# A change to a kernel

A Trainium2 kernel in Tile. Each change is traced through the code before it is run; then its result is given, and at the end why.

## The inputs

From the reference program:

~~~python
D_MODEL = 2048
BATCH = 1
SEQ = 256
DEPTH = 1
DEC_BATCH = 8
DEC_SEQ = 8
PAST_LEN = 2048
PAGE_SIZE = 128
MIX_WIDTH = D_MODEL
S5_WIDTH = MIX_WIDTH // 2
S5_GROUP = 16
S5_GROUPS = S5_WIDTH // S5_GROUP
S5_STATE = 64
HGRN_WIDTH = MIX_WIDTH - S5_WIDTH
HGRN_DK = 128
HGRN_DV = 128
HGRN_HEADS = HGRN_WIDTH // HGRN_DK
HGRN_CHUNK = 64
D_FF = 128 * ((8 * D_MODEL // 3 + 127) // 128)
IN_WIDTH = S5_WIDTH + 4 * HGRN_WIDTH
EPS = 1e-6
S5_DT_MIN = 1e-3
S5_DT_MAX = 1e-1
kernel_name = 'hymba_s5_hgrn2_macaron_decode_step'
_drawn_inputs = setup_inputs
def setup_inputs(seed: int = 0) -> dict:
    key = jax.random.key(seed)
    ks = jax.random.split(key, 32)
    f32 = jnp.float32
    nrm = lambda k, shape, s: jax.random.normal(k, shape, f32) * s
    G, N, Cg = S5_GROUPS, S5_STATE, S5_GROUP
    lam_im = (jnp.pi * jnp.arange(N, dtype=f32))[None, None, :] + nrm(ks[20], (DEPTH, G, N), 0.01)
    return {
        'x_prompt': nrm(ks[0], (BATCH, SEQ, D_MODEL), 1.0),
        'x_sample': nrm(ks[1], (DEC_BATCH, DEC_SEQ, D_MODEL), 1.0),
        'state_s5_re': nrm(ks[2], (DEPTH, DEC_BATCH, G, N), 0.3),
        'state_s5_im': nrm(ks[3], (DEPTH, DEC_BATCH, G, N), 0.3),
        'state_hgrn': nrm(ks[4], (DEPTH, DEC_BATCH, HGRN_HEADS, HGRN_DK, HGRN_DV), 0.5),
        'norm_pre': 1.0 + nrm(ks[5], (DEPTH, 3, D_MODEL), 0.02),
        'norm_post': 1.0 + nrm(ks[6], (DEPTH, 3, D_MODEL), 0.02),
        'ffn1_w_gate': nrm(ks[7], (DEPTH, D_MODEL, D_FF), D_MODEL ** -0.5),
        'ffn1_w_up': nrm(ks[8], (DEPTH, D_MODEL, D_FF), D_MODEL ** -0.5),
        'ffn1_w_down': nrm(ks[9], (DEPTH, D_FF, D_MODEL), D_FF ** -0.5),
        'ffn2_w_gate': nrm(ks[10], (DEPTH, D_MODEL, D_FF), D_MODEL ** -0.5),
        'ffn2_w_up': nrm(ks[11], (DEPTH, D_MODEL, D_FF), D_MODEL ** -0.5),
        'ffn2_w_down': nrm(ks[12], (DEPTH, D_FF, D_MODEL), D_FF ** -0.5),
        'w_in': nrm(ks[13], (DEPTH, D_MODEL, IN_WIDTH), D_MODEL ** -0.5),
        'w_out': nrm(ks[14], (DEPTH, MIX_WIDTH, D_MODEL), MIX_WIDTH ** -0.5),
        's5_lam_re': -0.5 + nrm(ks[15], (DEPTH, G, N), 0.01),
        's5_lam_im': lam_im,
        's5_log_dt': jax.random.uniform(ks[16], (DEPTH, G), f32,
                                        math.log(S5_DT_MIN), math.log(S5_DT_MAX)),
        's5_b_re': nrm(ks[17], (DEPTH, G, N, Cg), (2 * Cg) ** -0.5),
        's5_b_im': nrm(ks[18], (DEPTH, G, N, Cg), (2 * Cg) ** -0.5),
        's5_c_re': nrm(ks[19], (DEPTH, G, Cg, N), N ** -0.5),
        's5_c_im': nrm(ks[21], (DEPTH, G, Cg, N), N ** -0.5),
        's5_d': nrm(ks[22], (DEPTH, S5_WIDTH), 1.0),
        's5_w_glu': nrm(ks[23], (DEPTH, S5_WIDTH, S5_WIDTH), S5_WIDTH ** -0.5),
        's5_b_glu': nrm(ks[24], (DEPTH, S5_WIDTH), 0.01),
        'hgrn_lb': nrm(ks[25], (DEPTH, HGRN_WIDTH), 0.1),
        'hgrn_norm': 1.0 + nrm(ks[26], (DEPTH, HGRN_WIDTH), 0.02),
    }
def setup_inputs(seed=0):
    import zlib
    import numpy as np
    out = dict(_drawn_inputs(seed))
    spreads = {}
    factors = {'norm_post': 2.949, 's5_lam_re': 4.365, 's5_b_glu': 8.0, 'hgrn_norm': 4.708}
    for name, (base, spread) in spreads.items():
        noise = np.random.default_rng([zlib.crc32(name.encode()), seed]).standard_normal(out[name].shape)
        drawn = base * np.exp(spread * noise) if base else spread * noise
        out[name] = __import__('jax').numpy.asarray(drawn.astype(out[name].dtype))
    for name, factor in factors.items():
        out[name] = (out[name] * factor).astype(out[name].dtype)
    return out
~~~

## The kernel

This version passes the check below. Parts that the changes do not touch are left out, as marked.

~~~python
import numpy as np
import concourse.bass as bass
from concourse import mybir
F32 = mybir.dt.float32
F32R = mybir.dt.float32r
I32 = mybir.dt.int32
AF = mybir.ActivationFunctionType
OP = mybir.AluOpType
D = 2048
KC = D // 128
T = 320
TP = 256
TS = T - TP
DFF = 5504
FB = DFF // 128
GROUPS = [8, 8, 8, 8, 3, 8]
WIDE = 3
EPS = 1e-6
HALF = 1024
LEAD = 3
RAW = 2
PAIR = 2
HOLD = 8
FILL = 3
WARM_BETWEEN = 4
WARM = 7
BYPE = 9
BLK = 80
KEYS = 4
LAG = 2
WAIT = 5
TAKE = 2
NH = 8
G = 64
NJ = 40
LEVELS = (1, 2, 4, 8, 16, 32, 64)
MAGIC = 12582912.0
PI = 3.14159265358979323846
def plan():
    units = []
    def wide(blocks):
        tiles = [(w, k, c, key, k == 0, k == KC - 1, ("xg", k)) for k in range(KC) for (w, c, key) in blocks]
        for i in range(0, len(tiles), 16):
            units.append(tiles[i:i + 16])
    def full(w, c, key):
        units.append([(w, k, c, key, k == 0, k == KC - 1, ("xg", k)) for k in range(KC)])
# ... lines 47 to 49 left out
        def down(gi):
            f0, nf = starts[gi], GROUPS[gi]
            per = 2 if nf > 4 else 4
            for j in range(0, KC, per):
                units.append([(dn, f0 + f, j + b, ("d", n, gi, j + b), f == 0, f == nf - 1, ("hid", n, f0 + f))
                              for b in range(per) for f in range(nf)])
# ... lines 56 to 67 left out
        for hd in range(NH):
            for part in (2, 1, 3, 4):
                full(*z(8 * part + hd))
        def half(w, r0, n, key, rhs):
            for j in range(0, n, 2):
                order = [(b, k) for b in range(2) for k in range(8)]
                if j == 0:
                    order.sort(key=lambda p: p[1])
                units.append([(w, r0 + k, j + b, (key, j + b), k == 0, k == 7, (rhs, k)) for b, k in order])
# ... lines 77 to 83 left out
def pack_weights(units, weights):
    parts = []
    for tiles in units:
        a = np.empty((128, len(tiles), 128), np.float32)
        for i, (w, r, c, *_) in enumerate(tiles):
            a[:, i] = weights[w][128 * r:128 * r + 128, 128 * c:128 * c + 128]
        parts.append(a.reshape(-1))
    return np.concatenate(parts)
class Build:
# ... lines 93 to 105 left out
        self.after = []
        self.late = []
    def blk(self, dt=F32, name="b"):
        return self.pblk.tile([128, T], dt, tag="blk", name=name)
    def psum(self, name="ps"):
        return self.pps.tile([128, 512], F32, tag="ps", name=name)
    def run(self, ctx):
        tc = self.tc
        pool = lambda name, **k: ctx.enter_context(tc.tile_pool(name=name, **k))
# ... lines 115 to 119 left out
        self.pone = pool("one", bufs=1)
        self.ptwo = pool("two", bufs=2)
# ... lines 122 to 126 left out
    def setup(self):
        nc, a = self.nc, self.a
        c = self.pconst
        self.vecs = c.tile([128, 120], F32, name="vecs")
# ... lines 131 to 133 left out
        self.d_s5 = c.tile([16, G], F32, name="d_s5")
        self.b_glu = lambda k: self.vecs[:, 96 + k:97 + k]
        self.g_head = lambda k: self.vecs[:, 112 + k:113 + k]
        self.cst = c.tile([128, 400], F32, name="cst")
        self.ident = self.cst[:, 0:128]
# ... lines 139 to 143 left out
        self.eps = c.tile([128, 1], F32, name="eps")
        nc.vector.memset(self.eps, EPS)
        self.dummy = c.tile([128, 1], F32, name="dummy")
        self.one = c.tile([128, 1], F32, name="one")
# ... lines 148 to 152 left out
        self.masks = c.tile([128, 8 * 128 + 4], I32, name="masks")
        self.att = [c.tile([128, 448], F32, name=f"att{i}") for i in range(2)]
# ... lines 155 to 157 left out
        self.keys = [c.tile([128, T], F32, name=f"keys{i}") for i in range(KEYS)]
# ... lines 159 to 161 left out
        self.hsp = [a["x"], self.pdram.tile([128, KC, T], F32, name="hsp1"),
                    self.pdram.tile([128, KC, T], F32, name="hsp2")]
        self.side.append(self.mixer_consts())
        self.side.append(self.s5_build())
    def keep_warm(self, n, x):
        ps = self.psum()[:, :160]
        for _ in range(n):
            self.nc.tensor.matmul(ps, x[:, 0:128], x[:, 0:160], start=True, stop=True)
    def mixer_consts(self):
# ... lines 171 to 175 left out
        e = c.tile([128, 8], F32, name="lbe")
        p = c.tile([128, 8], F32, name="lbp")
        self.lb = c.tile([128, 8], F32, name="lb")
        self.oml = c.tile([128, 8], F32, name="oml")
# ... lines 180 to 189 left out
        for tiles in self.units:
# ... lines 191 to 232 left out
    def step(self):
        self.side = [g for g in self.side if next(g, "end") != "end"]
        self.behind = [g for g in self.behind if next(g, "end") != "end"]
    def load(self, u, pieces=1):
        u["raw"] = self.praw.tile([128, 2 * HALF], F32, tag="raw", name="raw")
        w = self.a["w"]
        n = u["n"]
        m = n // pieces
        for o in range(0, n, m):
            self.nc.sync.dma_start(u["raw"][:, o:o + m],
                                   bass.AP(tensor=w.tensor, offset=w.offset + u["off"] + o, ap=[[n, 128], [1, m]]))
    def cast_next(self, pieces=1):
        if self.split_at >= len(self.halves):
            return
        m = self.split_at
        u, o, tiles = self.halves[m]
        for j in range(m, min(m + 2 * RAW - 1, len(self.halves))):
            if self.halves[j][0]["raw"] is None:
                self.load(self.halves[j][0])
        n = len(tiles) * 128
        wh = self.pw.tile([128, HALF], F32R, tag="wh", name="wh")
        wl = self.pw.tile([128, HALF], F32R, tag="wl", name="wl")
        for p in range(0, n, n // pieces):
            q = slice(p, p + n // pieces)
            raw = u["raw"][:, o + q.start:o + q.stop]
            self.nc.scalar.activation(wh[:, q], raw, AF.Copy)
            self.todo.append((wl[:, q], raw, wh[:, q].bitcast(F32)))
        self.halves[m] = (u, o, tiles, wh, wl)
        self.split_at += 1
    def split_next(self):
        for wl, raw, wh in self.todo:
            self.nc.vector.tensor_tensor(wl, raw, wh, op=OP.subtract)
        self.todo = []
    def multiply(self, i):
        nc = self.nc
        u, o, tiles, wh, wl = self.halves[i]
        done = []
        for j, (w, r, c, key, first, last, rhs) in enumerate(tiles):
# ... lines 271 to 274 left out
            h, l = wh[:, 128 * j:128 * j + 128], wl[:, 128 * j:128 * j + 128]
            nc.tensor.matmul(ps, h, xh, start=first, stop=False)
            nc.tensor.matmul(ps, h, xl, start=False, stop=False)
            nc.tensor.matmul(ps, l, xh, start=False, stop=last)
            if last:
                done.append(key)
# ... lines 281 to 290 left out
        self.after = []
    def flush(self):
        for _, hl, x, hh in self.late:
            self.nc.vector.tensor_tensor(hl, x, hh.bitcast(F32), op=OP.subtract)
        self.late = []
    def get_rhs(self, key):
        if key[0] == "xg":
            self.more_xg(key[1] + 2)
            return self.xg[key[1]]
        while key not in self.rhs:
            assert self.side, key
            self.step()
        if any(key == late[0] for late in self.late):
            self.flush()
        return self.rhs[key]
    def split_act(self, key, x):
        nc = self.nc
        hh = self.blk(F32R, name="hh")
        hl = self.blk(F32R, name="hl")
        nc.scalar.activation(hh, x, AF.Copy)
        self.late.append((key, hl, x, hh))
        self.rhs[key] = (hh, hl)
    def rsqrt(self, ps, name):
        return self.rsqrt_end(ps, self.rsqrt_begin(ps), name)
    def rsqrt_begin(self, ps):
        y = self.blk(name="y")
        self.nc.scalar.activation(y, ps, AF.Abs_reciprocal_sqrt, bias=self.eps)
        return y
    def rsqrt_end(self, ps, y, name):
        nc = self.nc
        t = self.blk(name="t")
        r = self.blk(name=name)
        nc.vector.scalar_tensor_tensor(t, ps, EPS, y, op0=OP.add, op1=OP.mult)
        nc.vector.scalar_tensor_tensor(t, t, -0.5, y, op0=OP.mult, op1=OP.mult)
        nc.vector.scalar_tensor_tensor(r, t, 1.5, y, op0=OP.add, op1=OP.mult)
        return r
    def square_sum(self, st, src, k):
        nc = self.nc
        st["sq"] = self.blk(name="sq")
        nc.scalar.activation(st["sq"], src, AF.Square)
        if k == 0:
            st["ss"] = st["sq"]
        elif k < KC - 1:
            nc.vector.tensor_tensor(st["ss"], st["ss"], st["sq"], op=OP.add)
    def mean_square(self, st, between=lambda: None):
        ps = self.psum()[:, :T]
        self.nc.tensor.matmul(ps, self.mean_d, st["ss"], start=True, stop=False)
        between()
        self.nc.tensor.matmul(ps, self.mean_d, st["sq"], start=False, stop=True)
        return ps
    def load_h(self, n):
        self.h = [self.blk(name="h") for _ in range(KC)]
        for k in range(KC):
            self.nc.sync.dma_start(self.h[k], self.hsp[n][:, k])
    def prenorm_begin(self, n, r_post=None):
        self.xg = {}
        self.pre = dict(n=n, r_post=r_post)
        self.r = None
        self.xg_at = -1
        self.more_xg(2 if n > 0 else -1)
    def more_xg(self, k):
        while self.xg_at <= min(k, KC - 1):
            self.make_xg(self.xg_at)
            self.xg_at += 1
    def make_xg(self, k):
# ... lines 356 to 366 left out
        if k >= 0:
# ... lines 368 to 371 left out
            nc.vector.scalar_tensor_tensor(xl, self.h[k], self.gpre(n, k), xh.bitcast(F32), op0=OP.mult,
                                           op1=OP.subtract)
            self.xg[k] = (xh, xl)
        if new:
            if n > 0:
                nc.sync.dma_start(self.hsp[n][:, k + 1], h)
            self.xg[k + 1] = self.blk(F32R, name="xh")
            nc.scalar.activation(self.xg[k + 1], self.h[k + 1], AF.Identity, scale=self.gpre(n, k + 1))
    def prenorm_r(self):
        if self.r is None:
            self.r = self.rsqrt(self.mean_square(self.pre), "r")
        return self.r
    def fill_rest(self):
        while self.fill:
            self.fill.pop(0)()
            yield
    def accumulate(self, ps, j, first, last, n):
        nc = self.nc
        if first:
            if j == 0:
                self.acc = self.pbig.tile([128, KC, T], F32, tag="big", name="acc")
            nc.scalar.activation(self.acc[:, j], ps, AF.Copy)
            return
        nc.vector.tensor_tensor(self.acc[:, j], self.acc[:, j], ps, op=OP.add)
        if not last:
            return
        if j == 0:
            self.post = {}
# ... lines 400 to 402 left out
        if j < KC - 1:
            return
        self.rhs = {}
        assert len(self.fill) == (HOLD, 4, 0)[n]
        ms = self.mean_square(self.post, self.fill.pop(0) if self.fill else lambda: None)
        y = self.rsqrt_begin(ms)
        for f in self.fill[:FILL]:
# ... lines 410 to 415 left out
        if n < 2:
            self.prenorm_begin(n + 1, r_post=self.rsqrt_end(ms, y, "ra"))
            return
        sums = []
        def residual(k):
            if k < BYPE:
                sums.append(self.psum()[:, :T])
                nc.tensor.matmul(sums[k], self.ident, self.h[k], start=True, stop=False)
        for k in range(7):
            residual(k)
        r = self.rsqrt_end(ms, y, "ra")
        for k in range(KC):
            t, h = self.blk(name="t"), self.h[k]
            nc.vector.scalar_tensor_tensor(t, self.acc[:, k], self.gpost(n, k), r, op0=OP.mult, op1=OP.mult)
            if k < BYPE:
                nc.tensor.matmul(sums[k], self.ident, t, start=False, stop=True)
                nc.scalar.activation(h, sums[k], AF.Copy)
                if k == 6:
                    for j in range(7, BYPE):
                        residual(j)
            else:
                nc.vector.tensor_tensor(h, h, t, op=OP.add)
            nc.sync.dma_start(self.a["y"][:, k], h)
    def out_g(self, ps, n, f):
        nc = self.nc
        r = self.prenorm_r()
        t = self.blk(name="g")
        nc.vector.tensor_tensor(t, ps, r, op=OP.mult)
        nc.scalar.activation(t, t, AF.Silu)
        self.gate[f] = t
    def out_u(self, ps, n, f):
        nc = self.nc
        r = self.prenorm_r()
        u = self.blk(name="u")
        nc.vector.tensor_tensor(u, ps, r, op=OP.mult)
        def gated():
            nc.vector.tensor_tensor(u, u, self.gate.pop(f), op=OP.mult)
            self.split_act(("hid", n, f), u)
        self.after.append(gated)
    def out_d(self, ps, n, gi, j):
        self.accumulate(ps, j, gi == 0, gi == len(GROUPS) - 1, 0 if n == 1 else 2)
    def exp(self, y, x, n):
        nc = self.nc
# ... lines 459 to 461 left out
        nc.vector.tensor_scalar(t, r, 1.4426950408889634, MAGIC, op0=OP.mult, op1=OP.add)
        nc.vector.tensor_scalar(q, t, MAGIC, None, op0=OP.subtract)
        nc.vector.tensor_scalar(t.bitcast(I32), q, 127.0, 8388608.0, op0=OP.add, op1=OP.mult)
        yield
# ... lines 466 to 475 left out
    def sine(self, y, full, fine, rough, ph, n, mag):
# ... lines 477 to 479 left out
        nc.vector.tensor_scalar(k, t, MAGIC, None, op0=OP.add)
        nc.vector.tensor_scalar(k, k, MAGIC, None, op0=OP.subtract)
        yield
        nc.vector.scalar_tensor_tensor(t, k, -6.28125, fine, op0=OP.mult, op1=OP.add)
# ... lines 484 to 492 left out
    def s5_build(self):
        nc, a = self.nc, self.a
        self.md_in = self.pdram.tile([128, G // 2, 128], F32, name="md_in")
        self.md_c = self.pdram.tile([128, G, 64], F32, name="md_c")
        self.md_t = self.pdram.tile([128, G // 2, 64], F32, name="md_t")
        self.kd = self.pdram.tile([16, G, 64], F32, name="kd")
        tt, ts, stt = nc.vector.tensor_tensor, nc.vector.tensor_scalar, nc.vector.scalar_tensor_tensor
# ... lines 500 to 504 left out
        yield
        nc.sync.dma_start(self.md_t, zero[:, None, :64].to_broadcast([128, G // 2, 64]))
        lr, li, dt = par[:, 0:64], par[:, 64:128], par[:, 128:192]
        yield from pause(3)
# ... lines 509 to 511 left out
        tt(x1, lr, dt, op=OP.mult)
        tt(ang, li, dt, op=OP.mult)
        ahr = self.blk(F32R, name="ahr")
        nc.scalar.activation(ahr[:, :64], ang, AF.Copy)
        ah = ahr[:, :64].bitcast(F32)
        yield
        tt(al, ang, ah, op=OP.subtract)
        yield
        n = 5 * G
        v = lambda t: t[:, :n].rearrange("p (g m) -> p g m", m=5)
        by = lambda t: t[:, :, None].to_broadcast([128, G, 5])
        mt = self.mtab[:, None, :].to_broadcast([128, G, 5])
        e, full, fine, rough, p1, p2 = (self.blk(name="pt") for _ in range(6))
        tt(v(e), by(x1), mt, op=OP.mult)
        tt(v(full), by(ang), mt, op=OP.mult)
        yield
        tt(v(fine), by(ah), mt, op=OP.mult)
        tt(v(rough), by(al), mt, op=OP.mult)
# ... lines 530 to 535 left out
        at = self.blk(name="at")
        ar, ai = at[:, 0:64], at[:, 64:128]
        self.power = {}
        for m in (1, 4, 8, 16, 32):
# ... lines 540 to 545 left out
            if m > 1:
                pt = self.pconst.tile([128, 128], F32, name=f"a{m}")
                out = self.power[m] = (pt[:, 0:64], pt[:, 64:128])
            else:
                out = (ar, ai)
            for y, ph in zip(out, (2, 3)):
# ... lines 552 to 557 left out
        t1 = zu[:, 0:64]
        ts(ar, ar, 1.0, None, op0=OP.subtract)
        tt(den, lr, lr, op=OP.mult)
        tt(t0, li, li, op=OP.mult)
        tt(den, den, t0, op=OP.add)
        nc.vector.reciprocal(den, den)
        yield
        tt(zr, ar, lr, op=OP.mult)
        tt(t0, ai, li, op=OP.mult)
        tt(zr, zr, t0, op=OP.add)
        tt(zr, zr, den, op=OP.mult)
        yield
        tt(zi, ai, lr, op=OP.mult)
        tt(t1, ar, li, op=OP.mult)
        tt(zi, zi, t1, op=OP.subtract)
        tt(zi, zi, den, op=OP.mult)
        yield
        def make(quad, gl, b1, b2, bs, cr, ci):
# ... lines 576 to 578 left out
            for out, n, x1_, x2_ in ((pb, 4, b1, b2), (ca, 5, cr, ci)):
                o, tmp = four(out, n), four(self.blk(name="tmp"), n)
                x = lambda t: v(t)[:, gl:gl + 4, None, :].to_broadcast([128, 4, n, 16])
                p = lambda t: t[:, 4 * quad:4 * quad + 4, 0:n, None].to_broadcast([128, 4, n, 16])
                tt(tmp, x(x1_), p(p1), op=OP.mult)
                tt(o, x(x2_), p(p2), op=OP.mult)
# ... lines 585 to 591 left out
            def products():
                t.append(self.psum())
                for g in range(2):
                    nc.tensor.transpose(t[0][:, 128 * g:128 * g + 128], pb[:, 128 * g:128 * g + 128], self.ident)
                for g in range(4):
                    nc.tensor.matmul(t[0][0:16, 256 + 64 * g:320 + 64 * g], bs[:, 16 * (gl + g):16 * (gl + g) + 16],
                                     ca4[:, g, 0:4, :].rearrange("p m c -> p (m c)"), start=True, stop=True)
            def take():
                t.extend([self.blk(name="bc"), self.blk(name="kt")])
                nc.scalar.activation(t[1][:, :256], t[0][:, :256], AF.Copy)
                nc.scalar.activation(t[2][0:16, :256], t[0][0:16, 256:512], AF.Copy)
            if quad < G // 4 - HOLD:
                products()
                yield from pause(2)
                take()
            else:
                self.fill.append(lambda: (products(), take()))
                while not t:
                    yield
            bc, kt = t[1:]
            yield
            for g in range(4):
                d = kt[0:16, 64 * g:64 * g + 16]
                stt(d, self.ident[0:16, 0:16], self.d_s5[:, 4 * quad + g:4 * quad + g + 1], d, op0=OP.mult, op1=OP.add)
            yield from pause(2)
            nc.sync.dma_start(self.md_in[:, 2 * quad:2 * quad + 2, :].rearrange("p g n -> p (g n)"), bc[:, :256])
            nc.sync.dma_start(self.kd[:, 4 * quad:4 * quad + 4, :].rearrange("c g n -> c (g n)"), kt[0:16, :256])
            self.quads += 1
        self.quads = 0
        for q in range(4):
# ... lines 622 to 626 left out
            yield from pause(4)
            z = lambda t: t[:, g0:g0 + 16, None].to_broadcast([128, 16, 16])
            tt(v(b1), v(br), z(zr), op=OP.mult)
            tt(v(tm), v(bi), z(zi), op=OP.mult)
            tt(v(b1), v(b1), v(tm), op=OP.subtract)
            yield
            tt(v(b2), v(bi), z(zr), op=OP.mult)
            tt(v(tm), v(br), z(zi), op=OP.mult)
            tt(v(b2), v(b2), v(tm), op=OP.add)
            yield
            nc.scalar.activation(bs[0:64, :256], b1[0:64, :256], AF.Copy)
            nc.scalar.activation(bs[64:128, :256], b2[64:128, :256], AF.Copy)
            for t in (cr, ci):
                ts(t[:, :256], t[:, :256], self.sign, None, op0=OP.mult)
            yield
            for j in range(4):
                self.side.append(make(4 * q + j, 4 * j, b1, b2, bs, cr, ci))
                yield from pause(PAIR)
        while not self.scanning:
            yield
        kd = self.kd.rearrange("c (pair par) n -> c par pair n", par=2)
# ... lines 648 to 652 left out
    def out_z(self, ps, c):
# ... lines 654 to 657 left out
        if part == 0:
# ... lines 659 to 663 left out
            self.u[i] = t
            return
        if part == 2:
            self.heads[i] = {}
            self.side.append(self.head(i))
        nc.vector.tensor_tensor(t, ps, r, op=OP.mult)
# ... lines 670 to 674 left out
    def s5(self):
        nc, a = self.nc, self.a
        tt = nc.vector.tensor_tensor
        du = self.pdram.tile([8, 128, T], F32, name="du")
        big = self.pbig.tile([128, 2, NJ, G], F32, tag="big", name="vs")
        S, V = big[:, 0], big[:, 1]
        U = self.pone.tile([128, G // 2, 2 * NJ], F32, name="U")
        first, mout = {}, {}
        m_in = lambda b: S.rearrange("p j g -> p (j g)")[:, 512 * (b % 4):512 * (b % 4) + 512]
        def load_in(b):
            nc.sync.dma_start(m_in(b), self.md_in[:, 4 * b:4 * b + 4, :].rearrange("p g n -> p (g n)"))
        def load_out(b):
            m = mout[b] = [self.blk(name="mo")[:, :256] for _ in range(3)]
            for i in range(2):
                nc.sync.dma_start(m[i], self.md_c[:, 8 * b + 4 * i:8 * b + 4 * i + 4, :].rearrange("p g n -> p (g n)"))
            nc.sync.dma_start(m[2], self.md_t[:, 4 * b:4 * b + 4, :].rearrange("p g n -> p (g n)"))
        def gather(b0):
            for b in range(b0, b0 + 4):
                nc.sync.dma_start(du[b], self.u.pop(b))
            yield
            src = du[b0:b0 + 4].rearrange("b (g par c) t -> c par (b g) t", par=2, c=16)
            for k in range(4):
                for par in range(2):
                    r = 64 * par + 16 * (3 - k)
                    nc.sync.dma_start(U[r:r + 16, 4 * b0:4 * b0 + 16, :], src[:, par, :, 80 * k:80 * k + 80])
        def take_in(b, ps):
            x = first[b] = self.blk(name="vf")
            for par in range(2):
                src = ps[par][:, :T].rearrange("p (g e i) -> p g e i", e=2, i=NJ)
                nc.scalar.activation(x.rearrange("p (g par i) -> p g par i", par=2, i=NJ)[:, :, par], src[:, :, 0], AF.Copy)
                nc.scalar.activation(V[:, :, 8 * b + par:8 * b + 8:2].rearrange("p i g -> p g i"), src[:, :, 1], AF.Copy)
        def block(t, b):
            return t[:, :, 8 * b:8 * b + 8].rearrange("p i g -> p g i")
        def inputs(b0):
            for b in range(b0, b0 + 4):
                ps = [self.psum() for _ in range(2)]
                for g in range(4):
                    for par in range(2):
                        h = slice(64 * par, 64 * par + 64)
                        nc.tensor.matmul(ps[par][:, 80 * g:80 * g + 80], m_in(b)[h, 128 * g:128 * g + 128],
                                         U[h, 4 * b + g, :], start=True, stop=True)
                if b + 4 < 8:
                    load_in(b + 4)
# ... lines 718 to 723 left out
        def blockwise(b, out, state):
            x = first[b].rearrange("p (g i) -> p g i", i=NJ)
            x, v = (x, out) if state is None else (state, x)
            w = self.blk(name="w5").rearrange("p (g i) -> p g i", i=NJ)
            ar, ai = (t[:, 8 * b:8 * b + 8, None].to_broadcast([128, 8, NJ]) for t in self.power[4])
            recur(out, x, v, w, ar, ai)
        def recur(out, x, v, w, ar, ai):
            lo, hi = slice(0, 64), slice(64, 128)
            tt(w[lo], x[hi], ai[hi], op=OP.mult)
            tt(w[hi], x[lo], ai[lo], op=OP.mult)
            tt(w, w, v, op=OP.add)
            tt(out, x, ar, op=OP.mult)
            tt(out, out, w, op=OP.add)
        def advance(m, out, x, v, w, n):
            recur(out, x, v, w, *(t[:, None, :].to_broadcast([128, n, G]) for t in self.power[m]))
        def tmp(n):
            return self.blk(name="w5")[:, :n * G].rearrange("p (j g) -> p j g", g=G)
        while len(self.u) < 4:
            yield
# ... lines 743 to 746 left out
        yield from inputs(0)
        while 7 not in self.u:
            yield
        yield
# ... lines 751 to 754 left out
        assert self.quads == G // 4
        self.scanning = True
        nc.gpsimd.memset(S[:, 0, :], 0.0)
        nc.sync.dma_start(S[:, 32:40, :], a["s5_0"])
# ... lines 759 to 764 left out
        fin = self.pone.tile([128, 1, G], F32, name="fin")
        for j in range(8):
            advance(32, S[:, 4 * j + 4:4 * j + 5] if j < 7 else fin, S[:, 4 * j:4 * j + 1], V[:, 4 * j + 3:4 * j + 4],
                    tmp(1), 1)
            yield
# ... lines 770 to 781 left out
        dy = self.pdram.tile([4, G, 16, 2 * NJ], F32, name="dy")
# ... lines 783 to 788 left out
        for b in range(8):
# ... lines 790 to 795 left out
            for g in range(4):
                for par in range(2):
                    h = slice(64 * par, 64 * par + 64)
                    nc.tensor.matmul(o(g, par), mt[h, 64 * g:64 * g + 64], U[h, 4 * b + g, :], start=True, stop=False)
                for par in range(2):
                    i = 2 * g + par
                    nc.tensor.matmul(o(g, par), (c0, c1)[i // 4][:, 64 * (i % 4):64 * (i % 4) + 64],
                                     big[:, :, :, 8 * b + i], start=False, stop=True)
            if b + 2 < 8:
                load_out(b + 2)
            self.side.append(self.s5_take(b, ps, U, dy))
            del first[b]
    def s5_take(self, b, ps, U, dy):
        yield
        self.nc.scalar.activation(U[:, 4 * b:4 * b + 4, :].rearrange("p g j -> p (g j)"), ps[:, :T], AF.Copy)
        if b % 4 == 3:
            self.side.append(self.s5_scatter(b - 3, U, dy))
# ... lines 813 to 823 left out
            y[b] = self.blk(name="ys")
            nc.sync.dma_start(y[b].rearrange("p (k j) -> p k j", j=2 * NJ),
                              dy[:, 8 * b:8 * b + 8].rearrange("k g c j -> (g c) k j"))
        yield from pause(2)
        for b in range(b0, b0 + 4):
            nc.scalar.activation(y[b], y[b], AF.Gelu_apprx_tanh)
        for b in range(b0, b0 + 4):
            if b % 2 == 0:
                yield
            self.ys[b] = y[b]
            self.split_act(("ys", b), y[b])
    def out_glu(self, ps, j):
        nc = self.nc
        sg, y = self.blk(name="sg"), self.blk(name="yg")
        nc.scalar.activation(sg, ps, AF.Sigmoid, bias=self.b_glu(j))
        step = lambda x: x.rearrange("p (k e i) -> p k e i", k=4, e=2)
        nc.vector.tensor_tensor(y.rearrange("p (i e k) -> p k e i", k=4, e=2), step(self.ys[j]), step(sg), op=OP.mult)
        self.split_act(("yg", j), y)
    def split_heads(self):
        for hd in range(NH):
            while hd >= len(self.yo):
                yield
            self.split_act(("yh", hd), self.yo[hd])
            yield
    def out_wa(self, ps, j):
        if j == 0:
            self.side.append(self.split_heads())
        self.accumulate(ps, j, True, False, 1)
    def out_wb(self, ps, j):
        self.accumulate(ps, j, False, True, 1)
    def head(self, hd):
        nc, a, z = self.nc, self.a, self.heads[hd]
        tt, ts, stt = nc.vector.tensor_tensor, nc.vector.tensor_scalar, nc.vector.scalar_tensor_tensor
        act, mm, cp = nc.scalar.activation, nc.tensor.matmul, nc.vector.copy_predicated
        P, k, Sf = z["f"], self.blk(name="k"), self.blk(name="Sf")
        nc.gpsimd.memset(Sf, 1.0)
        act(P, P, AF.Identity, scale=self.oml[:, hd:hd + 1], bias=self.lb[:, hd:hd + 1])
        act(k, P, AF.Identity, scale=-1.0, bias=self.one)
        while "q" not in z:
            yield
        q = z["q"]
        A = self.att[hd % 2]
        qp, ks, qt, pa, x = {}, {1: k}, {}, {}, {}
        right = lambda t, h: t.rearrange("p (b two h) -> p b two h", two=2, h=h)[:, :, 1, :]
        flat = lambda t, h: t.rearrange("p (b h) -> p b h", h=h)
        diag = self.masks[:, 896:1024]
        def level(i):
            h = 1 << i
            n = T if h <= 4 else TP
            sides = lambda t: t[:, :n].rearrange("p (b two h) -> p b two h", two=2, h=h)
            if i % 2 == 0:
                qt[i // 2] = self.blk(name="qp")
            qp[h] = qt[i // 2][:, 160 * (i % 2):160 * (i % 2) + n // 2]
            tt(flat(qp[h], h), sides(q)[:, :, 1, :], sides(P)[:, :, 1, :], op=OP.mult)
            if 1 < h <= 16:
                ks[h] = self.keys[self.key_at % len(self.keys)]
                self.key_at += 1
                tt(sides(ks[h])[:, :, 0, :], sides(k)[:, :, 0, :], sides(Sf)[:, :, 0, :], op=OP.mult)
            elif h > 16:
                if h != 64:
                    x["kc"] = self.blk(name="kc")
                ks[h] = x["kc"][:, 128 * (h == 64):128 * (h == 64) + 128]
                tt(flat(ks[h], h), sides(k)[:, :, 0, :], sides(Sf)[:, :, 0, :], op=OP.mult)
            last = lambda t, s: sides(t)[:, :, s, h - 1:h].to_broadcast([128, n // (2 * h), h])
            tt(sides(Sf)[:, :, 0, :], sides(Sf)[:, :, 0, :], last(P, 1), op=OP.mult)
            if h < 128:
                tt(sides(P)[:, :, 1, :], sides(P)[:, :, 1, :], last(P, 0), op=OP.mult)
        def pairs(i):
            ps = pa[i] = self.psum()
            for j in (0, 1):
                h = 4 ** i << j
                if h == 128:
                    mm(ps[:, 128:256], ks[h], qp[h], start=True, stop=True)
                    continue
                if h >= 32:
                    for b in range(TP // (2 * h)):
                        p, c = (2 * h * b) % 128, 128 * j + h * b
                        if h == 32:
                            c = 128 * j + 32 * (b // 2)
                        mm(ps[p:p + h, c:c + h], ks[h][:, h * b:h * b + h], qp[h][:, h * b:h * b + h],
                           start=True, stop=True)
                    continue
                for t in range(2):
                    mm(ps[:, 128 * j + 64 * t:128 * j + 64 * t + 64], ks[h][:, 128 * t:128 * t + 128],
                       qp[h][:, 64 * t:64 * t + 64], start=True, stop=True)
                if h <= 4:
                    mm(ps[0:64, 256 + 32 * j:288 + 32 * j], ks[h][:, TP:], qp[h][:, 128:160], start=True, stop=True)
            if i == 3:
                for t in range(2):
                    mm(ps[:, 256 + 128 * t:384 + 128 * t], k[:, 128 * t:128 * t + 128], q[:, 128 * t:128 * t + 128],
                       start=True, stop=True)
            if i == 2:
                mm(ps[0:64, 256:320], k[:, TP:], q[:, TP:], start=True, stop=True)
        def take(i):
            ps = pa.pop(i)
            for j in (0, 1):
                h = 4 ** i << j
                if h == 128:
                    act(A[:, 256:384], ps[:, 128:256], AF.Copy)
                    continue
                if h >= 32:
                    for p in range(0, 128, 2 * h):
                        act(A[p:p + h, 0:256].rearrange("p (t c) -> p t c", t=2)[:, :, p + h:p + 2 * h],
                            flat(ps[p:p + h, 128 * j:128 * j + 2 * h], h), AF.Copy)
                    continue
                m = self.masks[:, 128 * (2 * i + j):128 * (2 * i + j) + 128]
                cp(right(A[:, 0:256], h), flat(m, h), flat(ps[:, 128 * j:128 * j + 128], h))
                if h <= 4:
                    cp(right(A[0:64, 384:448], h), flat(m[0:64, 0:32], h), flat(ps[0:64, 256 + 32 * j:288 + 32 * j], h))
            if i == 3:
                for t in range(2):
                    cp(A[:, 128 * t:128 * t + 128], diag, ps[:, 256 + 128 * t:384 + 128 * t])
            if i == 2:
                cp(A[0:64, 384:448], diag[0:64, 0:64], ps[0:64, 256:320])
        def turn(name, src):
            ps = x[name] = self.psum()
            for t in range(2):
                nc.tensor.transpose(ps[:, 128 * t:128 * t + 128], src[:, 128 * t:128 * t + 128], self.ident)
            nc.tensor.transpose(ps[0:64, 256:384], src[:, TP:], self.ident)
        def turned(name):
            ps, t, s = x[name], self.blk(name="tok"), self.blk(name="toks")
            act(t[:, :256], ps[:, :256], AF.Copy)
            act(s[0:64, :128], ps[0:64, 256:384], AF.Copy)
            x[name] = (t[:, 0:128], t[:, 128:256], s[0:64, :128])
        def load():
            x["s0"] = self.ptwo.tile([128, 8, 128], F32, tag="s0", name="s0")
            nc.sync.dma_start(x["s0"], a["hgrn_0"][:, hd])
        def ends():
            x["qs"] = x["kc"][:, 256:320]
            tt(x["qs"], q[:, TP:], P[:, TP:], op=OP.mult)
            x["kt"] = self.blk(name="kt")
            tt(x["kt"], k, Sf, op=OP.mult)
            x["tot"] = self.ptwo.tile([128, 8], F32, tag="tot", name="tot")
            act(x["tot"], P[:, TP:].rearrange("p (b t) -> p b t", t=8)[:, :, 7], AF.Copy)
        def batches():
            x["vb"] = self.ptwo.tile([64, 4, 128], F32, tag="vb", name="vb")
            for b in range(4):
                act(x["vb"][:, b], x["v"][2], AF.Identity,
                    scale=self.masks[0:64, 1024 + b:1025 + b].bitcast(F32))
        def outputs():
            po, s0, v = self.psum()[:, :T], x["s0"], x["v"]
            x["o"] = po
            mm(po[:, 0:128], v[0], A[:, 0:128], start=True, stop=True)
            mm(po[:, 128:256], v[0], A[:, 256:384], start=True, stop=False)
            mm(po[:, 128:256], v[1], A[:, 128:256], start=False, stop=True)
            mm(po[:, 256:320], v[2], A[0:64, 384:448], start=True, stop=False)
        def from_states():
            po, s0 = x["o"], x["s0"]
            for b in range(8):
                mm(po[:, 256 + 8 * b:264 + 8 * b], s0[:, b], x["qs"][:, 8 * b:8 * b + 8], start=False, stop=b == 7)
        def states():
            x["st"] = st = [None, None, self.psum()]
            kt, v = x["kt"], x["v"]
            for t in range(2):
                mm(st[2][:, 0:128], kt[t], v[t], start=t == 0, stop=t == 1)
        def prompt_states():
            x["sp"] = self.blk(name="sp")
            act(x["sp"][:, 0:128], x["st"][2][:, 0:128], AF.Copy)
            x["st"][2] = None
            nc.sync.dma_start(a["hgrn_p"][:, hd], x["sp"][:, 0:128])
        def sample_states(t):
            ps = x["st"][t] = self.psum()
            mm(ps, x["kt"][2][32 * t:32 * t + 32], x["vb"][32 * t:32 * t + 32].rearrange("p b v -> p (b v)"),
               start=True, stop=True)
        def held_states(t):
            sample_states(t)
            e = [self.blk(name="st")[:, :256] for _ in range(2)]
            for i in range(2):
                act(e[i], x["st"][t][:, 256 * i:256 * i + 256], AF.Copy)
            x["held", t] = e
        def decay():
            for b in range(8):
                act(x["s0"][:, b], x["s0"][:, b], AF.Identity, scale=x["tot"][:, b:b + 1])
        def square():
            x["sq"] = self.blk(name="sq")
            act(x["sq"], x["o"], AF.Square)
        def new_states(t):
            s4 = x["s0"][:, 4 * t:4 * t + 4].rearrange("p b v -> p (b v)")
            tt(s4, s4, x["st"][t], op=OP.add)
            x["st"][t] = None
        def held_new_states(t):
            for i in range(2):
                s2 = x["s0"][:, 4 * t + 2 * i:4 * t + 2 * i + 2].rearrange("p b v -> p (b v)")
                tt(s2, s2, x["held", t][i], op=OP.add)
        def mean():
            x["ms"] = self.psum()[:, :T]
            mm(x["ms"], self.mean_h, x["sq"], start=True, stop=True)
        def store():
            nc.sync.dma_start(a["hgrn_s"][:, hd], x["s0"])
        def finish():
            r = self.rsqrt_end(x["ms"], x["y"], "rh")
            o = x["y"] = self.blk(name="o")
            tt(o, x["o"], r, op=OP.mult)
            stt(o, o, self.g_head(hd), z["g"], op0=OP.mult, op1=OP.mult)
        end = 9 + LAG + WAIT
        steps = [(i, lambda i=i: level(i)) for i in range(8)]
        steps += [(2 * i + 1 + LAG, lambda i=i: pairs(i)) for i in range(4)]
        steps += [(4, lambda: turn("v", z["v"])), (6, batches), (6 + LAG, load), (8, ends),
                  (8 + LAG, lambda: turn("kt", x["kt"])), (10 + LAG, states), (end, outputs), (end + 1, from_states),
                  (end + 2, decay), (end + 2, mean)]
        early = [(2 * i + TAKE + LAG, lambda i=i: take(i)) for i in range(4)]
        early += [(5, lambda: turned("v")), (9 + LAG, lambda: turned("kt")), (11 + LAG, prompt_states),
                  (end + 2, square), (end + 3, lambda: x.update(y=self.rsqrt_begin(x["ms"]))), (end + 4, finish),
                  (end + 5, lambda: self.yo.append(x["y"]))]
        for t in range(2):
            if hd < NH - 2:
                steps.append((end + 2 + t, lambda t=t: sample_states(t)))
                early.append((end + 4 + t, lambda t=t: new_states(t)))
            else:
                steps.append((10 + LAG, lambda t=t: self.fill.append(lambda: held_states(t))))
        x["t"] = 0
        def first():
            for at, f in sorted(early, key=lambda p: p[0]):
                while x["t"] + 1 < at or at >= end + 4 and "g" not in z:
                    yield
                f()
            x["done"] = True
        self.first.append(first())
        for at, f in sorted(steps, key=lambda p: p[0]):
            while x["t"] < at:
                yield
                x["t"] += 1
            while at == 4 and "v" not in z:
                yield
            f()
        while "done" not in x:
            yield
            x["t"] += 1
        if hd >= NH - 2:
            for t in range(2):
                while ("held", t) not in x:
                    yield
                held_new_states(t)
                yield
        store()
def pause(n):
    for _ in range(n):
        yield
def constants():
    cst = np.zeros((128, 400), np.float32)
    cst[:, 0:128] = np.eye(128)
    cst[:, 128:256] = 1.0 / D
    cst[:, 256:384] = 1.0 / 128
    cst[:, 384:389] = np.arange(5)
    low, high = slice(0, 64), slice(64, 128)
    cst[low, 393], cst[high, 393] = np.pi / 2, 0
    cst[low, 394], cst[high, 394] = np.pi, np.pi / 2
    cst[:, 395] = np.pi / 2
    cst[low, 397], cst[high, 397] = 1, -1
    s = np.arange(128)[:, None]
    masks = np.zeros((128, 1028), np.int32)
    for i, h in enumerate(LEVELS):
        t = np.arange(128).reshape(-1, 2, h)[:, 1].reshape(-1)
        m = (s // h) % 2 == 0
        m = m & (s // (2 * h) == t // (2 * h))
        masks[:, 128 * i:128 * i + 128] = np.concatenate([m, m], 1)
    masks[:, 896:1024] = np.eye(128)
    masks[:, 1024:1028] = (s % 32 // 8 == np.arange(4)).astype(np.float32).view(np.int32)
    return {"cst": cst, "masks": masks}
def arrays(inp, units):
    inp = {n: np.asarray(v) for n, v in inp.items()}
    f = np.ascontiguousarray
    cols = lambda v: v.reshape(-1, 128).T
    x = np.concatenate([inp["x_prompt"].reshape(TP, D), inp["x_sample"].reshape(TS, D)], 0)
    A = {"x": f(x.T.reshape(KC, 128, T).transpose(1, 0, 2))}
    names = ["ffn1_w_gate", "ffn1_w_up", "ffn1_w_down", "ffn2_w_gate", "ffn2_w_up", "ffn2_w_down",
             "w_in", "w_out", "s5_w_glu"]
    A["w"] = pack_weights(units, {n: inp[n][0] for n in names})
    A["vecs"] = f(np.concatenate([cols(inp[n]) for n in ("norm_pre", "norm_post", "s5_b_glu", "hgrn_lb",
                                                        "hgrn_norm")], 1))
    A["d_s5"] = f(inp["s5_d"].reshape(G, 16).T)
# ... lines 1095 to 1102 left out
    A.update(constants())
    return A
OUT = {"y": (128, KC, T), "s5p": (128, G), "s5s": (128, 8, G), "hgrn_p": (128, NH, 128), "hgrn_s": (128, NH, 8, 128)}
def results(r):
    f = np.ascontiguousarray
    y = r["y"].transpose(2, 1, 0).reshape(T, D)
    p, s = r["s5p"], r["s5s"]
    return (f(y[:TP]).reshape(1, TP, D), f(y[TP:]).reshape(8, 8, D),
            f(p[:64].T)[None, None], f(p[64:].T)[None, None],
            f(r["hgrn_p"].transpose(1, 0, 2))[None, None],
            f(s[:64].transpose(1, 2, 0))[None], f(s[64:].transpose(1, 2, 0))[None],
            f(r["hgrn_s"].transpose(2, 1, 0, 3))[None])
def build(nc, tc, A, O):
    from contextlib import ExitStack
    with ExitStack() as ctx:
        Build(tc, {**A, **O}, plan()).run(ctx)
def kernel(**inputs):
    import concourse.bacc as bacc
    import concourse.tile as tile
    from concourse.bass_utils import run_bass_kernel_spmd
    A = arrays(inputs, plan())
    nc = bacc.Bacc("TRN2", target_bir_lowering=False, num_devices=1)
    ins = {n: nc.dram_tensor(n, v.shape, mybir.dt.from_np(v.dtype), kind="ExternalInput").ap() for n, v in A.items()}
    outs = {n: nc.dram_tensor(n, s, F32, kind="ExternalOutput").ap() for n, s in OUT.items()}
    with tile.TileContext(nc) as tc:
        build(nc, tc, ins, outs)
    r = run_bass_kernel_spmd(nc, [A], core_ids=[0])
    return results(r.results[0])
~~~

## The check

Each version is built for the chip and then run in the instruction-level simulator with its race detector on. The run must end, and the outputs must be finite and agree with the reference within bounds. A version can fail by a data race, a semaphore race, a deadlock, NaN or inf, wrong values, a read of memory that it has not written, or a refusal by the build. The simulator fills memory that was never written with NaN and refuses most reads of bytes that still belong to an earlier tile. Tile gives a tile its slot at its first write; tiles of one tag take their slots in the order in which the code first writes them, while other ready work may be reordered; a deadlock over slots is found when the kernel is built.

## Change 1, to the kernel above

~~~diff
--- before.py
+++ after.py
@@ -863,6 +863,7 @@
             yield
         q = z["q"]
         A = self.att[hd % 2]
+        held = hd >= NH - 2
         qp, ks, qt, pa, x = {}, {1: k}, {}, {}, {}
         right = lambda t, h: t.rearrange("p (b two h) -> p b two h", two=2, h=h)[:, :, 1, :]
         flat = lambda t, h: t.rearrange("p (b h) -> p b h", h=h)
@@ -935,16 +936,35 @@
                     cp(A[:, 128 * t:128 * t + 128], diag, ps[:, 256 + 128 * t:384 + 128 * t])
             if i == 2:
                 cp(A[0:64, 384:448], diag[0:64, 0:64], ps[0:64, 256:320])
+        def thrice(name, src):
+            if not held:
+                x[name, 0] = self.blk(name="rep")[:, :192]
+                act(x[name, 0].rearrange("p (t c j) -> p t c j", t=2, c=3),
+                    src[:, TP:].rearrange("p (t j) -> p t j", t=2)[:, :, None, :].to_broadcast([128, 2, 3, 32]), AF.Copy)
         def turn(name, src):
             ps = x[name] = self.psum()
             for t in range(2):
                 nc.tensor.transpose(ps[:, 128 * t:128 * t + 128], src[:, 128 * t:128 * t + 128], self.ident)
-            nc.tensor.transpose(ps[0:64, 256:384], src[:, TP:], self.ident)
+            if held:
+                nc.tensor.transpose(ps[0:64, 256:384], src[:, TP:], self.ident)
+                return
+            for t in range(2):
+                nc.tensor.transpose(ps[0:96, 256 + 128 * t:384 + 128 * t], x[name, 0][:, 96 * t:96 * t + 96], self.ident)
         def turned(name):
-            ps, t, s = x[name], self.blk(name="tok"), self.blk(name="toks")
+            ps, t = x[name], self.blk(name="tok")
             act(t[:, :256], ps[:, :256], AF.Copy)
-            act(s[0:64, :128], ps[0:64, 256:384], AF.Copy)
-            x[name] = (t[:, 0:128], t[:, 128:256], s[0:64, :128])
+            x[name] = [t[:, 0:128], t[:, 128:256], None]
+            if held or name == "v":
+                s = self.blk(name="toks")
+                x[name][2] = s[0:64, :128]
+                for p in ((0, 64),) if held else ((0, 32), (32, 64)):
+                    o = 256 + (128 if p[0] else 0)
+                    act(s[p[0]:p[1], :128], ps[p[0]:p[1], o:o + 128], AF.Copy)
+            if not held:
+                e = x[name, 3] = self.blk(F32R, name="three")[0:96, :256]
+                act(e, ps[0:96, 256:512], AF.Copy)
+                r = slice(32, 64) if name == "v" else slice(64, 96)
+                tt(e[r], ps[r, 256:512], e[r].bitcast(F32), op=OP.subtract)
         def load():
             x["s0"] = self.ptwo.tile([128, 8, 128], F32, tag="s0", name="s0")
             nc.sync.dma_start(x["s0"], a["hgrn_0"][:, hd])
@@ -956,7 +976,13 @@
             x["tot"] = self.ptwo.tile([128, 8], F32, tag="tot", name="tot")
             act(x["tot"], P[:, TP:].rearrange("p (b t) -> p b t", t=8)[:, :, 7], AF.Copy)
         def batches():
-            x["vb"] = self.ptwo.tile([64, 4, 128], F32, tag="vb", name="vb")
+            if not held:
+                x["vb"] = self.pone.tile([96, 2, 4, 128], F32R, tag="vb", name="vb")
+                for b in range(4):
+                    act(x["vb"][:, :, b], x["v", 3].bitcast(F32).rearrange("p (t v) -> p t v", t=2), AF.Identity,
+                        scale=self.masks[0:96, 1024 + b:1025 + b].bitcast(F32))
+                return
+            x["vb"] = self.pone.tile([96, 2, 4, 128], F32, tag="vb", name="vb")[0:64, NH - 1 - hd]
             for b in range(4):
                 act(x["vb"][:, b], x["v"][2], AF.Identity,
                     scale=self.masks[0:64, 1024 + b:1025 + b].bitcast(F32))
@@ -983,6 +1009,9 @@
             nc.sync.dma_start(a["hgrn_p"][:, hd], x["sp"][:, 0:128])
         def sample_states(t):
             ps = x["st"][t] = self.psum()
+            if not held:
+                mm(ps, x["kt", 3][:, 128 * t:128 * t + 128], x["vb"][:, t].rearrange("p b v -> p (b v)"), start=True, stop=True)
+                return
             mm(ps, x["kt"][2][32 * t:32 * t + 32], x["vb"][32 * t:32 * t + 32].rearrange("p b v -> p (b v)"),
                start=True, stop=True)
         def held_states(t):
@@ -1018,15 +1047,15 @@
         end = 9 + LAG + WAIT
         steps = [(i, lambda i=i: level(i)) for i in range(8)]
         steps += [(2 * i + 1 + LAG, lambda i=i: pairs(i)) for i in range(4)]
-        steps += [(4, lambda: turn("v", z["v"])), (6, batches), (6 + LAG, load), (8, ends),
-                  (8 + LAG, lambda: turn("kt", x["kt"])), (10 + LAG, states), (end, outputs), (end + 1, from_states),
+        steps += [(4, lambda: thrice("v", z["v"])), (5, lambda: turn("v", z["v"])), (end - 2, batches), (6 + LAG, load), (8, ends),
+                  (8, lambda: thrice("kt", x["kt"])), (8 + LAG, lambda: turn("kt", x["kt"])), (10 + LAG, states), (end, outputs), (end + 1, from_states),
                   (end + 2, decay), (end + 2, mean)]
         early = [(2 * i + TAKE + LAG, lambda i=i: take(i)) for i in range(4)]
-        early += [(5, lambda: turned("v")), (9 + LAG, lambda: turned("kt")), (11 + LAG, prompt_states),
+        early += [(6, lambda: turned("v")), (9 + LAG, lambda: turned("kt")), (11 + LAG, prompt_states),
                   (end + 2, square), (end + 3, lambda: x.update(y=self.rsqrt_begin(x["ms"]))), (end + 4, finish),
                   (end + 5, lambda: self.yo.append(x["y"]))]
         for t in range(2):
-            if hd < NH - 2:
+            if not held:
                 steps.append((end + 2 + t, lambda t=t: sample_states(t)))
                 early.append((end + 4 + t, lambda t=t: new_states(t)))
             else:
@@ -1049,7 +1078,7 @@
         while "done" not in x:
             yield
             x["t"] += 1
-        if hd >= NH - 2:
+        if held:
             for t in range(2):
                 while ("held", t) not in x:
                     yield
~~~

### Trace

1. The diff, hunk by hunk.
 - `held = hd >= NH - 2`: true for heads 6 and 7.
 - `thrice`: new; heads 0-5 write a `rep` tile (tag `blk`, 192 columns).
 - `turn`: heads 0-5 make two 96-row transposes into PSUM columns 256:384 and 384:512.
 - `turned`: adds `three`, F32R `[96, 256]`, tag `blk`; `toks` is made only for `v` or held heads.
 - `batches`: `vb` moves from `ptwo` to `pone` as `[96, 2, 4, 128]`; held heads take `[0:64, NH - 1 - hd]`.
 - `sample_states`: heads 0-5 use one K=96 F32R matmul per half.
 - Schedule: `turn("v")` 4→5, `turned("v")` 5→6, `batches` 6→`end - 2`, `thrice` at 4 and 8. Two conditions are renamed.

2. Does `thrice` read made data?
 - Its `v` call is at 4, where `while at == 4 and "v" not in z` still waits.
 - Its `kt` call shares step 8 with `ends`, listed earlier; the sort is stable, so `x["kt"]` is written first.
 - Output `(t c j)` is 2×3×32 = 192 elements; the input broadcasts `c`. Columns 0:96 hold tokens 0-31 three times, 96:192 tokens 32-63 three times. All 192 are written.

3. Do the transposes fit? `x[name, 0][:, 96 * t:96 * t + 96]` is `[128, 96]`, so each output is `[96, 128]`. The last ends at column 512, the end of the 2 KiB bank. Rows 96-127 there stay unwritten, and `turned` reads only `ps[0:96, 256:512]`. Nothing accumulates, so the cleared bits do no harm.

4. Is `x["v"][2]` right for heads 0-5? The loop copies rows 0:32 from columns 256:384 (tokens 0-31, first copy). It copies rows 32:64 from 384:512, the second copy of the t=1 group, tokens 32-63. That is tokens 0-63 in order, as `outputs` needs. `kt[2]` stays `None` there; `states` uses only `kt[0]` and `kt[1]`, and the new `sample_states` returns before the old read.

5. Is the three-term product right? `e` first holds the rounded high part in all 96 rows. For `v`, rows 32:64 become the remainder: (hi, lo, hi). For `kt`, rows 64:96 do: (hi, hi, lo). The K=96 sum is hi·hi + hi·lo + lo·hi, the terms `multiply` forms in three matmuls. The subtraction has one PSUM and one SBUF input, starts at 32 or 64, and is elementwise in place with an F32R output, as the split tiles already are. Values close.

6. Does the mask match? `s % 32 // 8 == b` repeats every 32 rows, so rows 0:96 carry it in each copy. For t=1, local row 8b+i is token 32+8b+i, sequence 4+b, which `new_states` adds into `s0[:, 4 * t:...]`. The four trips of b write all of `[96, 2, 4, 128]`. The matmul is `[96, 128]` by `[96, 512]`: one bank, both operands F32R.

7. Do moved reads keep their order? `turn("v")` at 5 and `turned` at 6 keep the one-step gap; `first()` runs an entry when `x["t"] + 1 >= at`, as before. `batches` at 9+2+5-2 = 14 follows `turned` and precedes `sample_states` at 18 and 19. For held heads the fill append is at 12, before 14. The fills run in `accumulate` with n=1, whose assertion expects four. That unit needs all eight `yo`, and head 7's comes at about 21. Every held `batches` therefore precedes its use in code order.

8. One `vb` slot for heads 0-5: the tile lives from 14 to 19, five steps. If the next head reaches 14 early, its first write waits for the two matmuls of the head before. Those matmuls need only their own `vb`, their `kt` and PSUM, so nothing there depends on the later tile.

9. Heads 6 and 7: does the one slot form a cycle?
 - Each calls `self.pone.tile` separately; the indices 1 and 0 select halves of two different tiles, so nothing is shared. Head 7's tile needs the slot that head 6's holds.
 - Head 6's reads, `held_states(0)` and `(1)`, are coded after head 7's `batches`. The activation of head 7 must therefore wait for later code.
 - Does any of that later code need head 7's `vb`? Its only reader is `sample_states` of head 7, through the fills. Head 7's `outputs` read `v[2]` and `A`; `yo`, `wb` and the post norm do not touch `vb`.
 - The fill order is 6/0, 6/1, 7/0, 7/1. Head 6's PSUM tiles and `st` blocks precede head 7's in their tags. The chain is head 6 matmuls, release, head 7 `batches`, head 7 matmuls: linear. Other ready work may pass the waiting activation, so this closes provided the free `blk` slots suffice.

10. What is kept longer by that wait? Head 7's `toks`, a `blk` slot, lives until its `batches` run. The fills' `st` blocks of head 6 need later `blk` slots. The residual blocks number 16 and the eight fill blocks come after the scan and heads 0-5 have drained. The pool's own line is left out (`BLK = 80` is printed), and no exhaustion is shown.

11. `blk` pressure in heads 0-5: `rep` lives about one or two steps, `three` for `v` from 6 to 14, and `three` for `kt` stands beside the lost `kt` `toks`. At most about two more blocks per active head. Every one is released by work that does not wait on a later block of the same head; the margin is unprinted.

12. Space: before, `ptwo` held 2 × 4×128×4 = 4096 bytes per partition. Now `pone` holds 1 × 2×4×128×4 = 4096. The growth is zero.

13. Engines: the PSUM reads are by ScalarE and VectorE only, the transposes write fp32 into PSUM, and the 32-row pieces start at multiples of 32. The Trainium skill's PSUM page asks that engines be kept apart by bank and quadrant; the dependencies on the one `ps` tile order transposes, copies and subtraction.

14. Weighing: the arithmetic, layouts and write coverage close. The riskiest access is head 7's first write of `vb` in the single slot while head 6's reads are coded later. It closes because `held_states` of head 6 depends on nothing that reads head 7's `vb`. The remaining doubt is a slot deadlock, there or in `blk`, and no printed line completes such a cycle. The forecast is a pass, with deadlock the main alternative.

Verdict before the run: it passes the check (chance of passing: 64 in 100).

### Result

The version deadlocked.

~~~text
DeadlockException: Deadlock detected!
Tile vb_14471 (needed by I-14472, InstActivation from kernel.py::987) is waiting for a slot of tag 'vb' (without tag= or offset=, a tile's tag is its name) of pool 'one' (bufs=1); all of that tag's slots are held by vb_14088.
Tile raw_14513 (needed by I-14514, InstDMACopy from kernel.py::242) is waiting for a slot of tag 'raw' (without tag= or offset=, a tile's tag is its name) of pool 'raw' (bufs=2); all of that tag's slots are held by raw_14363, raw_14438.
If the tiles on a line above must be live at the same time, raise bufs= for their tag or give some of them another tag.
  line 1156, in kernel: with tile.TileContext(nc) as tc:
~~~

## Trying a fix

By the hunk numbers, line 987 is the held branch of `batches`. There `vb_14471` waits for `vb_14088`, the one `vb` slot of pool `one`. Heads 6 and 7 each call `self.pone.tile`, although `NH - 1 - hd` picks index 1 and index 0 of what could be one tile. Head 6's reads are in `held_states`, run from `self.fill` in `accumulate`, after head 7's `batches` in code. Step 9 counted on other work passing that activation. The `raw` line shows weight loads stopped too: `raw_14513` waits for `raw_14363` and `raw_14438`, which `cast_next` reads, likely on the same blocked ScalarE. Without those weights the fills are never reached. Moving `vb` from two slots to `bufs=1` set this off. Both held heads must be live together: one shared tile does that without the extra 4096 bytes of a second slot.

~~~diff
--- before.py
+++ after.py
@@ -983,5 +983,7 @@
                         scale=self.masks[0:96, 1024 + b:1025 + b].bitcast(F32))
                 return
-            x["vb"] = self.pone.tile([96, 2, 4, 128], F32, tag="vb", name="vb")[0:64, NH - 1 - hd]
+            if hd == NH - 2:
+                self.held_vb = self.pone.tile([96, 2, 4, 128], F32, tag="vb", name="vb")
+            x["vb"] = self.held_vb[0:64, NH - 1 - hd]
             for b in range(4):
                 act(x["vb"][:, b], x["v"][2], AF.Identity,
~~~

Head 6 takes the slot once, after head 5's matmuls, and head 7 writes the other half without a new slot. The halves are disjoint and together take 4096 bytes, as before. Head 6 starts earlier and should reach step 14 first, so the attribute exists. The `raw` wait should clear with the `vb` wait. What remains is `blk` pressure from `rep` and `three`, or a numeric or build fault that the deadlock hid; a pass is likelier. Chance of passing: 80 in 100.

The patched version passed the check.

The pass confirms that one shared tile ends the slot wait. The message does not name the heads, but in the patched version head 6 still waits for head 5's slot, so the wait that the patch removed is that of head 7 on head 6. It does not test the link from `raw` to ScalarE, and the patched version was not run on a chip. The patch cures the fault, adds no order and gives up no part of the change. Another place to mend is the held branch's pool: its former `ptwo` should serve, at the cost of more space, but this was not run. That head 6 reaches `batches` first rests partly on left-out lines.

## Why change 1 failed

The rule that decides the case: a tile's slot is taken at its first write and freed after its last use, so tiles of one tag that must be live together need as many slots. It comes in part from the statement of the check on slots, and the message applies it. Before the change the held `vb` came from `ptwo`, whose `bufs=2` gave heads 6 and 7 a slot each.

On a chip. The build stops while the instructions are being ordered, so no program exists and nothing reaches a chip.

The trace in hindsight. Step 9 went wrong. It found the held slot and that head 6's reads come later, then closed with "Other ready work may pass the waiting activation". That was taken as a promise. It asked only who reads head 7's `vb` and never which later ScalarE instructions the release of head 6's tile needs.

Step 7 already had the distance: the fills need all eight `yo`. Head 7's `square` is at `end + 2` = 18, after `batches` at 14, and `act(x["sq"], x["o"], AF.Square)` runs on ScalarE, as does each weight cast, `nc.scalar.activation(wh[:, q], raw, AF.Copy)`. So "The chain is head 6 matmuls, release, head 7 `batches`" left out its own start. The message shows only the waits for `vb` and `raw` slots; that ScalarE work was held behind the waiting activation is inferred from them.

Step 10 looked for the cycle in `blk`, which the message does not name. Step 12's 4096 bytes are right, but two slots had become one, which a byte sum hides. Step 14 leaned on step 9's closing.

To carry over. When a tag moves from two slots to one, find the holder's last read, and list what must run before it, above all on the engine that makes the next tile's first write. If such work is coded after that write, do not count on reordering to break the cycle.
